# A change to a kernel

A Trainium2 kernel in raw Bass. Each change is traced through the code before it is run; then its result is given, and at the end why.

## The inputs

From the reference program:

~~~python
D_MODEL = 1024
BATCH = 1
SEQ = 512
DEPTH = 2
HEAD_DIM = 64
N_HEADS = 16
DIL_WINDOWS = (128, 512, 2048)
DIL_RATES = (1, 4, 16)
N_DIL = 3
N_KV_HEADS = 2
CMP_STRIDE = 16
CMP_LEN = 32
CMP_HIDDEN = 128
SEL_BLOCK = 64
N_SELECT = 16
SLIDE_WINDOW = 512
D_FF = 2816
Q_BLOCK = 128
ROPE_THETA = 10000.0
EPS = 1e-6
DEPTH_2 = 1
D_MIX = D_MODEL
D_LRU = D_MIX // 2
D_CONV = D_MIX - D_LRU
LRU_HEADS = 8
LRU_HEAD_DIM = D_LRU // LRU_HEADS
LRU_CONV_WIDTH = 4
LRU_C = 8.0
LRU_A_MIN = 0.9
LRU_A_MAX = 0.999
CONV_GROUPS = 8
CONV_GROUP_DIM = D_CONV // CONV_GROUPS
CONF_KERNEL = 31
PEER_HEADS = 8
PEER_N_KEYS = 128
PEER_N_EXPERTS = PEER_N_KEYS ** 2
PEER_D_QUERY = 256
PEER_HALF = PEER_D_QUERY // 2
PEER_TOPK = 16
PEER_BLOCK = 128
_drawn_inputs = setup_inputs
def setup_inputs(seed=0):
    out = dict(first_inputs(seed))
    for name, value in second_inputs(seed + 1).items():
        if name != "x":
            out[name + "_2"] = value
    return out
def setup_inputs(seed=0):
    import zlib
    import numpy as np
    out = dict(_drawn_inputs(seed))
    spreads = {}
    factors = {'a_q_gain': 6.881,
     'a_k_gain': 7.149,
     'kv_norm_g': 4.644,
     'kv_k_gain': 8.0,
     'b_q_gain': 8.0,
     'lru_b_rg_2': 36.591,
     'lru_b_ig_2': 7.661,
     'conf_norm_g_2': 13.964,
     'conf_norm_b_2': 15.289,
     'beta_lru_2': 17.473,
     'beta_conv_2': 18.682,
     'ffn_norm_g_2': 15.642,
     'final_norm_g_2': 8.694,
     'mix_norm_g_2': 2.744}
    for name, (base, spread) in spreads.items():
        noise = np.random.default_rng([zlib.crc32(name.encode()), seed]).standard_normal(out[name].shape)
        drawn = base * np.exp(spread * noise) if base else spread * noise
        out[name] = __import__('jax').numpy.asarray(drawn.astype(out[name].dtype))
    for name, factor in factors.items():
        out[name] = (out[name] * factor).astype(out[name].dtype)
    return out
~~~

## The kernel

This version passes the check below. Parts that the changes do not touch are left out, as marked.

~~~python
import concourse.bass as bass
import numpy as np
from concourse import mybir
from contextlib import ExitStack
F32 = mybir.dt.float32
F32R = mybir.dt.float32r
BF16 = mybir.dt.bfloat16
U32 = mybir.dt.uint32
ALU = mybir.AluOpType
ACT = mybir.ActivationFunctionType
AX = mybir.AxisListType
P = 128
T = 512
D = 1024
# ... lines 15 to 17 left out
HD = 64
NH = 16
NEG = -1.0e30
EPS = 1e-6
SLAB = 2048
NB = T // P
# ... lines 24 to 39 left out
def scratch(k, ctx, name, shape, dt=F32):
    k.made += 1
    return ctx.enter_context(k.nc.sbuf_tensor(f"{name}_{k.made}", shape, dt))
def signals(k, ctx, prefix, names):
    made = {n: ctx.enter_context(k.nc.semaphore(prefix + n)) for n in names}
    ctx.callback(lambda: [k.nc.gpsimd.sem_clear(sem) for sem in made.values()])
    return made
# ... lines 47 to 84 left out
def mm3_moving(k, out, x_hi, x_lo, slot, col, n, start, stop):
    mm = k.nc.tensor.matmul
    hi, lo = k.whi[:, slot, col:col + n], k.wlo[:, slot, col:col + n]
    mm(out, x_hi, hi, start=start, stop=False)
    mm(out, x_hi, lo, start=False, stop=False)
    return mm(out, x_lo, hi, start=False, stop=stop)
# ... lines 91 to 93 left out
class Ada:
    def __init__(self, k, ctx, base, ring=ADA_RING):
# ... lines 96 to 115 left out
    def add(self, i, m):
        k, ve = self.k, self.k.nc.vector
        ve.wait_ge(self.slot_in[m % self.ring], 16 * (4 * i + self.loaded + m // self.ring + 1))
        slot = self.slots[m % self.ring]
        ve.scalar_tensor_tensor(slot, slot, 1.0, self.c, ALU.mult, ALU.mult,
                                accum_out=k.mod[:, bass.ds(16 * i + m + 8 * self.base, 1)]).then_inc(self.s["used"], 1)
    def columns(self, i, half):
        k, ve = self.k, self.k.nc.vector
        ve.wait_ge(self.s["used"], 16 * i + 8 * half + 8 + self.ring)
        at = bass.ds(16 * i + 8 * (half + self.base), KT)
# ... lines 126 to 129 left out
        k, ve = self.k, self.k.nc.vector
# ... lines 131 to 151 left out
        blk = ctx.enter_context(nc.Block(no_gpsimd_drain=True))
        @blk.sync
        def _(sp):
            sp.dma_start(k.h[:], d["x"]).then_inc(const, 16)
            sp.dma_start(k.cols[:], d["cols"]).then_inc(par_in, 16)
            sp.dma_start(k.ident[:], d["ident"]).then_inc(const, 16)
            load_slab(k, sp, 0, 0)
            load_slab(k, sp, 0, 1)
            sp.wait_ge(const, 32)
            sp.sem_inc(k.n["h"], KT)
        @blk.gpsimd
        def _(gp):
            ada.load_c(gp, d)
            for m in range(2 * KT):
                ada.load(gp, d, 0, m)
        @blk.scalar
        def _(act):
            ada.silu_c(act)
            for t in range(KT):
                norm_square(k, act, t, t, ring)
            norm_warm(k, act)
            norm_std(k, act)
            split_hi(k, 0, 0)
        @blk.tensor
        def _(pe):
            pe.sem_inc(k.slab_used, 2)
            pe.wait_ge(ones, 1)
            for t in range(KT):
                norm_sum(k, pe, t, ring)
# ... lines 181 to 208 left out
        last = k.nc.tensor.matmul(bank(k, SUM_BANK, 1, b), ring[:, n % 2, b * P:(b + 1) * P], k.ones[:, 0:1],
                                  start=n == 0 and b == 0, stop=n == KT - 1 and b == NB - 1)
# ... lines 211 to 217 left out
    V = k.nc.vector
# ... lines 219 to 225 left out
        last = k.nc.tensor.matmul(bank(k, rb, P, b * P), k.r4[:, 1, b:b + 1].to_broadcast([P, P]), k.ident[:],
                                  start=True, stop=True)
    last.then_inc(k.n["r"], 1)
def norm_high(k, act, stage, shift, between=None):
    for t in range(KT):
        act.wait_ge(k.n["scaled"], KT * k.heads + t + 1)
        k.nc.scalar.activation(k.xh[:, t, :], stage[:, t % 2, :], ACT.Identity,
                               bias=0.0 if shift is None else shift[:, t:t + 1]).then_inc(k.n["hi"], 1)
        if t == 2 and between:
            between()
def norm_low(k, ve, stage, gain, shift, rb, permuted=False, between=None):
    V = k.nc.vector
    ve.wait_ge(k.n["r"], k.heads + 1)
    def scaled(t):
        if t > 1:
            ve.wait_ge(k.n["lo"], KT * k.heads + t - 1)
        src, r, dst = k.h[:, t, :], bank(k, rb), stage[:, t % 2, :]
        if permuted:
            src = src.rearrange("p (m r) -> p r m", r=4)
            r = r.rearrange("p (m r) -> p r m", r=4)
            dst = dst.rearrange("p (r m) -> p r m", r=4)
        V.scalar_tensor_tensor(dst, src, gain[:, t:t + 1], r, ALU.mult, ALU.mult).then_inc(k.n["scaled"], 1)
# ... lines 248 to 258 left out
def stage_ffn(k, name, norm, gate, d=None, ada_base=None):
# ... lines 260 to 264 left out
    with ExitStack() as ctx:
# ... lines 266 to 273 left out
        blk = ctx.enter_context(nc.Block(no_gpsimd_drain=True))
# ... lines 275 to 281 left out
        def _(sp):
            two_step(sp, n_in + n_out, lambda i, c: load_slab(k, sp, i, c), f + 2)
        if ada:
            @blk.gpsimd
            def _(gp):
                ada.load_c(gp, d)
                with gp.Fori(0, 3) as i:
                    for m in range(2 * KT):
                        ada.load(gp, d, i, m)
# ... lines 291 to 310 left out
        def _(ve):
# ... lines 312 to 315 left out
            def up(i, c, it):
# ... lines 317 to 324 left out
                nc.vector.tensor_tensor(hl[:, bass.ds(2 * i + c, 1), :], sil[:, c % 2:c % 2 + 1, :],
                                        hh[:, bass.ds(2 * i + c, 1), :].bitcast(F32), ALU.subtract).then_inc(hid_lo, 1)
# ... lines 327 to 394 left out
def bank(k, b, n=T, at=0):
    return k.ps[:, b * T + at:b * T + at + n]
# ... lines 397 to 404 left out
def stage_project_dilated(k, d, hf, norm, qkT, vt, mask):
    nc = k.nc
    f = FIRST["qkv"] + 18 * hf
    with ExitStack() as ctx:
        def sb(name, shape, dt=F32):
            return scratch(k, ctx, name, shape, dt)
# ... lines 411 to 416 left out
        s = signals(k, ctx, "dp_", ("const", "proj", "sq", "var", "std", "chain", "freed", "rot", "tr", "trc", "tab", "kept"))
        blk = ctx.enter_context(nc.Block(no_gpsimd_drain=True))
# ... lines 419 to 424 left out
        def _(sp):
            sp.dma_start(rope[:], d["rope_perm"]).then_inc(s["const"], 16)
            sp.dma_start(gains[:], d["gains"][:, 0:6, :]).then_inc(s["const"], 16)
            if hf == 0:
                sp.dma_start(k.h_dram, k.h[:].rearrange("p k t -> p (k t)")).then_inc(s["kept"], 16)
                sp.dma_start(mask[:], d["mask_dil"]).then_inc(s["kept"], 16)
            two_step(sp, 18, lambda i, c: load_slab(k, sp, i, c), f + 2)
            if hf == 0:
                sp.wait_ge(s["kept"], 32)
# ... lines 434 to 440 stand in the diff
                        for r in range(NB):
                            if part == 0:
                                pe.wait_ge(s["freed"], 12 * g + 4 * c + r + 1)
                            for q in range(4):
# ... lines 445 to 452 stand in the diff
                        last.then_inc(k.slab_used, 1)
                        if part == 0 and c > 0:
                            for r in range(NB):
                                n = 8 * g + 4 * (c - 1) + r
                                pe.wait_ge(s["rot"], n + 1)
                                pe.wait_ge(s["trc"], n + 1)
                                for pair in range(4):
                                    last = nc.tensor.transpose(bank(k, 4 + r, P, pair * P),
                                                               rot[:, r, pair * P:(pair + 1) * P], k.ident[:])
# ... lines 462 to 473 stand in the diff
            if hf == 0:
                norm_high(k, act, rot, norm[1])
            with act.Fori(0, 3) as g:
                for c in range(3):
                    split_hi(k, 3 * g, f + 2 * c + 1)
                    if c > 0:
                        for r in range(NB):
                            act.wait_ge(s["tr"], 8 * g + 4 * (c - 1) + r + 5)
                            dst = qkT[:, c - 1, bass.ds(g, 1), :, r * P:(r + 1) * P].rearrange("p a h m -> p (a h) m")
                            nc.scalar.activation(dst, heads(bank(k, 4 + r), 4), ACT.Copy).then_inc(s["trc"], 1)
# ... lines 484 to 491 left out
        def _(ve):
            V = nc.vector
            ve.sem_inc(s["freed"], 4)
# ... lines 495 to 497 left out
            with ve.Fori(0, 3) as g:
                for c in range(3):
                    split_lo(k, 3 * g, f + 2 * c + 1)
                    split_lo(k, 3 * g, f + 2 * c + 2)
                    if c == 2:
                        for r in range(NB):
                            wait_proj(ve, g, c, r)
                            V.tensor_copy(vt[:, bass.ds(g, 1), r, :].rearrange("p a n -> p (a n)"),
                                          bank(k, r)).then_inc(s["freed"], 1)
# ... lines 507 to 514 left out
                    for r in range(NB):
# ... lines 516 to 521 left out
                        V.reciprocal(rinv[:], ss[:]).then_inc(s["chain"], 1)
                        ve.wait_ge(s["chain"], 3 * n + 2)
                        V.tensor_tensor(heads(t[:]), heads(bank(k, r)), rinv[:].unsqueeze(2).to_broadcast([P, 8, HD]),
                                        ALU.mult).then_inc(s["freed"], 1)
                        ve.wait_ge(s["freed"], 12 * g + 4 * c + r + 5)
                        rope_mul(V, heads(t[:]), heads(a[:]), heads(b[:]), tab[:, r, 0, :], tab[:, r, 1, :])\
                            .then_inc(s["chain"], 1)
                        ve.wait_ge(s["chain"], 3 * n + 3)
                        ve.wait_ge(s["tr"], n + 1)
                        V.tensor_tensor(rot[:, r, :], a[:], b[:], ALU.add).then_inc(s["rot"], 1)
                        ve.wait_ge(s["rot"], n + 1)
# ... lines 533 to 668 stand in the diff
    with ExitStack() as ctx:
        ring = scratch(k, ctx, "norm_ring", [P, 2, T])
        out = lambda m: bank(k, (m + SUM_BANK) % KT)
        s = signals(k, ctx, "op_", ("tr", "hi", "lo", "h_back", "y"))
        blk = ctx.enter_context(nc.Block(no_gpsimd_drain=True))
        o = k.h[:].rearrange("p k t -> p (k t)").rearrange("p (r n) -> p r n", r=NB)
        @blk.sync
        def _(sp):
            if attention:
                sp.wait_ge(s["tr"], KT)
            if attention or saved:
                sp.dma_start(k.h[:].rearrange("p k t -> p (k t)"), k.h_dram).then_inc(s["h_back"], 16)
            for c in range(4):
                load_slab(k, sp, 0, f + 2 + c)
        @blk.tensor
        def _(pe):
            for kt in range(KT if attention else 0):
                for r in range(NB):
                    last = nc.tensor.transpose(bank(k, kt, P, r * P), o[:, r, kt * P:(kt + 1) * P], k.ident[:])
                last.then_inc(s["tr"], 1)
# ... lines 689 to 703 left out
        def _(act):
            for kt in range(KT if attention else 0):
                act.wait_ge(s["tr"], kt + 1)
                nc.scalar.activation(k.xh[:, kt, :], bank(k, kt), ACT.Copy).then_inc(s["hi"], 1)
# ... lines 708 to 716 left out
        def _(ve):
# ... lines 718 to 721 left out
            for c in range(4):
                split_lo(k, 0, f + 1 + c)
                for half in range(2):
                    m = 2 * c + half
                    ve.wait_ge(*((k.slab_used, f + c + 3) if half else (s["y"], c + 1)))
                    if (attention or saved) and m == 0:
                        ve.wait_ge(s["h_back"], 16)
                    h, y = k.h[:, m, :], out(m)
                    if permuted:
                        h, y = h.rearrange("p (m r) -> p r m", r=NB), heads(y, NB)
                    if gate is None:
                        nc.vector.tensor_tensor(h, y, h, ALU.add).then_inc(k.n["h"], 1)
                    else:
                        nc.vector.scalar_tensor_tensor(h, y, gate[:, m:m + 1], h, ALU.mult, ALU.add)\
# ... lines 736 to 738 left out
def stage_dilated(k, d, norm, gate):
    nc = k.nc
    with ExitStack() as ctx:
        qkT = scratch(k, ctx, "qkT", [P, 2, 3, 4, T], F32)
        vt = scratch(k, ctx, "v_tok", [P, 3, NB, T], F32)
        mask = scratch(k, ctx, "mask_dil", [P, 9, P], F32)
# ... lines 745 to 751 stand in the diff
    NC = 31
    with ExitStack() as ctx:
        def sb(name, shape, dt=F32):
            return scratch(k, ctx, name, shape, dt)
# ... lines 756 to 762 left out
        st = sb("kv_st", [P, 2, 8])
        kT, vn = sb("nsa_kT", [HD, 2, 2, T]), sb("nsa_v", [P, 2, NB, P])
        kcT, vc = sb("nsa_kcT", [HD, 2, 31]), sb("nsa_vc", [31, 2, HD])
        s = signals(k, ctx, "kv_", ("const", "ct", "hid", "sq", "std", "kt", "win", "red", "var", "rinv", "tn", "gn", "mul", "rot",
              "freed", "ph1", "tr", "ph2", "trc", "kc", "vc", "kept"))
        blk = ctx.enter_context(nc.Block(no_gpsimd_drain=True))
        def tok(c0, n):
            return k.ps[:].rearrange("p (b n) -> p b n", b=8)[:, 0:NB, c0:c0 + n]
        k2 = k.ps[0:NC, 7 * T:7 * T + 2 * HD].rearrange("p (h d) -> p h d", h=2)
        @blk.sync
        def _(sp):
            for dst, src in ((w1[:], d["phi_w1"]), (w2[:], d["phi_w2"]), (pos[:], d["cmp_pos"]),
                             (rope[:], d["rope_nat"]), (gains[:], d["gains"][:, 7:10, :])):
                sp.dma_start(dst, src).then_inc(s["const"], 16)
            for c in range(3):
                load_slab(k, sp, 0, f + 2 + c)
            sp.wait_ge(s["freed"], 2)
            sp.dma_start(k.kv_dram["vn"], vn[:]).then_inc(s["kept"], 16)
            sp.wait_ge(s["kt"], 4)
            sp.dma_start(k.kv_dram["kT"], kT[:]).then_inc(s["kept"], 16)
            sp.wait_ge(s["vc"], 1)
            sp.dma_start(k.kv_dram["vc"], vc[:]).then_inc(s["kept"], 16)
            sp.wait_ge(s["kc"], 1)
            sp.dma_start(k.kv_dram["kcT"], kcT[:]).then_inc(s["kept"], 16)
            sp.wait_ge(s["kept"], 64)
        @blk.tensor
        def _(pe):
# ... lines 790 to 797 left out
            for c in (1, 2):
                slab_ready(k, 0, f + c)
                if c == 2:
                    pe.wait_ge(s["freed"], 1)
# ... lines 802 to 823 left out
                last.then_inc(s["tr"], 1)
# ... lines 825 to 836 left out
        def _(act):
            norm_high(k, act, ct, mod[1], lambda: split_hi(k, 0, f + 1))
            act.wait_ge(k.slab_used, f + 3)
            nc.scalar.activation(ct[:], k.ps[:, 4 * T:6 * T].rearrange("p (i t) -> p i t", i=2),
                                 ACT.Copy).then_inc(s["ct"], 1)
            split_hi(k, 0, f + 2)
            for c in (1, 2):
# ... lines 844 to 847 left out
                nc.scalar.activation(st[:, 0, :], st[:, 0, :], ACT.Sqrt).then_inc(s["std"], 1)
# ... lines 849 to 853 left out
                act.wait_ge(s["tr"], c)
# ... lines 855 to 867 left out
        def _(ve):
# ... lines 869 to 872 left out
            blocks = ct[:].rearrange("p i (c l) -> p i l c", l=16)
            for i in range(2):
                for part in range(2):
                    for odd in range(2):
                        for h in range(2):
                            src = slice(HD * h, HD * h + HD)
# ... lines 879 to 904 left out
                V.tensor_copy(vn[:, c - 1, :, :], tok(P, P)).then_inc(s["freed"], 1)
# ... lines 906 to 921 left out
def stage_project_nsa(k, d, norm, qT, gates, rs, kk, kc, vz, vcb):
    nc = k.nc
    f = FIRST["wq"]
    with ExitStack() as ctx:
        def sb(name, shape, dt=F32):
            return scratch(k, ctx, name, shape, dt)
# ... lines 928 to 934 left out
        kT, kcp = sb("nq_kT", [HD, 2, 2, T]), sb("nq_kcp", [HD, 2, 32])
        s = signals(k, ctx, "nq_", ("zero", "keys", "keys_hi", "keys_lo", "const", "proj", "sq", "red", "var", "std", "freed", "mul",
              "q", "tr", "trc", "tab", "wgh", "wgl", "gates", "gT", "gtr", "gcopy", "kept"))
        blk = ctx.enter_context(nc.Block(no_gpsimd_drain=True))
# ... lines 939 to 941 left out
        def _(sp):
# ... lines 943 to 948 left out
            blocks = vz[:, HD:HD + 16 * P].rearrange("p (n a d) -> p n a d", a=2, d=HD)
# ... lines 950 to 960 left out
        def _(gp):
            nc.gpsimd.memset(kcp[:], 0.0).then_inc(s["zero"], 1)
            nc.gpsimd.memset(vcb[:], 0.0).then_inc(s["zero"], 1)
            nc.gpsimd.memset(vz[:, 0:16 * P].rearrange("p (n a d) -> p n a d", a=2, d=HD)[:, :, 0, :], 0.0).then_inc(s["zero"], 1)
            nc.gpsimd.memset(vz[:, 16 * P:16 * P + HD], 0.0).then_inc(s["zero"], 1)
# ... lines 966 to 1012 left out
        def _(act):
            def copies(c):
                for n in range(8 * c, 8 * c + 8):
                    r, i = divmod(n - 8 * c, 2)
                    act.wait_ge(s["tr"], n + 1)
                    nc.scalar.activation(qT[:, i, 4 * c:4 * c + 4, r * P:(r + 1) * P], heads(bank(k, 4 + n % 4), 4),
                                         ACT.Copy).then_inc(s["trc"], 1)
# ... lines 1020 to 1077 left out
                    ve.sem_inc(s["freed"], 1)
# ... lines 1079 to 1086 left out
def stage_attend_nsa(k, d, qT, gates, rs, kk, kc, vz, vcb):
    nc = k.nc
    NC, G, PAIRS = 32, 2 * NH, NH // 2
    with ExitStack() as ctx:
        def sb(name, shape, dt=F32):
            return scratch(k, ctx, name, shape, dt)
        qs = sb("na_q", [P, 4, 2, T], F32R)
        sm = sb("na_sm", [P, 4, 10 * P])
        smc = sb("na_smc", [P, 2, NB, 2, NC])
        ptc = sb("na_ptc", [2 * NC, 2, T])
        causal, mcmp = sb("na_causal", [P, T]), sb("na_cmp", [P, NB, NC])
        mx, ng, den = sb("na_mx", [P, 4, NB]), sb("na_ng", [P, 4, NB]), sb("na_den", [P, 4, NB])
        rd, w = sb("na_rd", [P, 2, NB]), sb("na_w", [P, 2, NB])
        mc, dc, rc, wc = (sb("na_" + n, [P, NB, 2]) for n in ("mc", "dc", "rc", "wc"))
        pt = k.h[:].rearrange("p k t -> p (k t)")
# ... lines 1102 to 1104 left out
        blk = ctx.enter_context(nc.Block(no_gpsimd_drain=True))
# ... lines 1106 to 1122 left out
        def queries(h):
            own, other = slice(HD * (h % 2), HD * (h % 2) + HD), slice(HD - HD * (h % 2), P - HD * (h % 2))
            return own, other, qT[own, :, h // 2, :]
        @blk.sync
        def _(sp):
            sp.dma_start(causal[:], d["mask_causal"]).then_inc(s["const"], 16)
            sp.dma_start(mcmp[:], d["mask_cmp"]).then_inc(s["const"], 16)
        @blk.gpsimd
        def _(gp):
            for h in range(1, NH):
                own, _, src = queries(h)
                if h >= 4:
                    gp.wait_ge(s["s"], item(2 * (h - 4) + 1, 3) + 1)
                    gp.wait_ge(s["s"], item_c((h - 4) // 2) + 1)
                nc.gpsimd.tensor_copy(qs[own, h % 4, :, :], src).then_inc(s["qhi"], 1)
        @blk.tensor
        def _(pe):
            def scores(g, b):
# ... lines 1141 to 1167 left out
            def turn(g, c):
                if c == 0:
                    pe.wait_ge(s["scaled"], g + 1)
                    pe.wait_ge(s["scaled3"], g + 1)
                to = room(chunk(g, c))
                for kb, at in CHUNKS[c]:
                    for b in range(kb, NB):
                        src = span(b)[0] + kb * P
                        last = nc.tensor.transpose(bank(k, to, P, at + (b - kb) * P), sm[:, g % 4, src:src + P], k.ident[:])
                last.then_inc(s["tr"], 1)
# ... lines 1178 to 1234 left out
            def exps(g, b):
                at, n = span(b)
                if b == 0:
                    act.wait_ge(s["neg"], g + 1)
                A(sm[:, g % 4, at:at + n], sm[:, g % 4, at:at + n], ACT.Exp, scale=rs[:, b, g // 2:g // 2 + 1], bias=ng[:, g % 4, b:b + 1],
                  accum_out=den[:, g % 4, b:b + 1]).then_inc(s["exp"], 1)
# ... lines 1241 to 1401 left out
    V = k.nc.vector
# ... lines 1403 to 1413 left out
        blk = ctx.enter_context(nc.Block(no_gpsimd_drain=True))
        @blk.sync
        def _(sp):
            two_step(sp, 8, lambda i, c: load_slab(k, sp, i, c), f + 2)
# ... lines 1418 to 1493 left out
        blk = ctx.enter_context(nc.Block(no_gpsimd_drain=True))
        @blk.sync
        def _(sp):
            sp.dma_start(gones[:], d["group_ones"]).then_inc(s["const"], 16)
# ... lines 1498 to 1565 left out
        blk = ctx.enter_context(nc.Block(no_gpsimd_drain=True))
        @blk.sync
        def _(sp):
            sp.dma_start(wgt[:], d["lru_w"]).then_inc(s["const"], 16)
        @blk.tensor
        def _(pe):
            pe.wait_ge(s["const"], 16)
            pe.wait_ge(s["tap"], 16)
            for dr in range(2):
                if dr == 1:
                    pe.wait_ge(s["gate"], 8)
                for j in range(2):
                    for t in range(4):
                        nc.tensor.matmul(bank(k, 4 * j + t), wgt[:, dr, j, t, :], xc[:, t, :], start=True, stop=True)\
                            .then_inc(s["mm"], 1)
# ... lines 1581 to 1647 left out
                V.tensor_scalar(th[:], hb[:], -1.0, 0.0, ALU.mult, ALU.max).then_inc(s["one"], 1)
# ... lines 1649 to 1673 left out
        blk = ctx.enter_context(nc.Block(no_gpsimd_drain=True))
        @blk.scalar
        def _(act):
            for t in (0, 1, 4, 5, 2, 6):
                nc.scalar.activation(sq[:, t, :], y[:, t, :], ACT.Square).then_inc(s["sq"], 1)
            act.wait_ge(s["mean"], 1)
            nc.scalar.activation(r8[:, 0, :], r8[:, 0, :], ACT.Sqrt).then_inc(s["std"], 1)
            for t in range(KT):
                act.wait_ge(s["scaled"], t + 1)
                nc.scalar.activation(k.xh[:, t, :], sq[:, t, :], ACT.Copy).then_inc(s["hi"], 1)
        @blk.gpsimd
        def _(gp):
            for t in BY_POOL:
                nc.gpsimd.tensor_tensor(sq[:, t, :], y[:, t, :], y[:, t, :], ALU.mult).then_inc(s["pool_sq"], 1)
        @blk.tensor
        def _(pe):
            pe.wait_ge(s["sum"], len(ADDS))
            for n in range(2 * NB):
                last = nc.tensor.matmul(k.ps[:, n:n + 1], sums[:, n // NB, (n % NB) * P:(n % NB + 1) * P],
                                        k.ones[:, 0:1], start=True, stop=True)
            last.then_inc(s["all"], 1)
            pe.wait_ge(s["r8"], 1)
            for n in range(2 * NB):
                last = nc.tensor.matmul(bank(k, 1 + n // NB, P, (n % NB) * P), r8[:, 1, n:n + 1].to_broadcast([P, P]),
                                        k.ident[:], start=True, stop=True)
            last.then_inc(s["rinv"], 1)
# ... lines 1700 to 1719 left out
            def low(t):
                ve.wait_ge(s["hi"], t + 1)
                V.tensor_tensor(k.xl[:, t, :], sq[:, t, :], k.xh[:, t, :].bitcast(F32), ALU.subtract)
# ... lines 1723 to 1739 left out
TD = NBD * P
ROWS = 4
# ... lines 1742 to 1753 left out
def stage_peer(k, d, norm, out):
# ... lines 1755 to 1757 left out
    with ExitStack() as ctx:
        def into(stack):
            return lambda name, shape, dt=F32: scratch(k, stack, name, shape, dt)
        sb = into(ctx)
# ... lines 1762 to 1765 left out
        rows, x_tok = sb("ph_rows", [P, ROWS, D]), sb("ph_x", [P, D])
# ... lines 1767 to 1803 left out
        blk = ctx.enter_context(nc.Block(no_gpsimd_drain=True))
# ... lines 1805 to 1912 left out
        def scores(pe, i, c):
            pe.wait_ge(s["qc"], 2 * i + c + 1)
            if not (isinstance(i, int) and 2 * i + c < 1):
                pe.wait_ge(s["sc"], 2 * i + c)
            for half in range(2):
                for r in range(NB):
                    last = nc.tensor.matmul(bank(k, 4 + half, P, r * P), qt[:, c % 2, half, r * P:(r + 1) * P],
                                            keys[:, bass.ds(4 * i + 2 * c + half, 1), :].rearrange("p a n -> p (a n)"),
                                            start=True, stop=True)
            last.then_inc(s["smm"], 1)
# ... lines 1923 to 1940 left out
        def values(pe, h, j, first=False, final=False):
# ... lines 1942 to 2011 left out
        def _(act):
            A = nc.scalar.activation
# ... lines 2014 to 2020 left out
            def exps(i, c):
                act.wait_ge(s["sub"], 2 * i + c + 1)
                A(ex[:], diff[:], ACT.Exp).then_inc(s["ex"], 1)
# ... lines 2024 to 2131 left out
        def _(ve):
# ... lines 2133 to 2225 left out
            def dot(turns, i, n):
                row_ready(turns, i, n)
                row = rows[:, n % ROWS, :]
                V.scalar_tensor_tensor(row, row, 1.0, x_tok[:], ALU.mult, ALU.mult,
                                       accum_out=dots[:, bass.ds(turns * ROWS * i + n, 1)]).then_inc(s["row_used"], 1)
# ... lines 2231 to 2262 left out
            ve.sem_inc(s["chained"], 1)
# ... lines 2264 to 2267 left out
            ve.wait_ge(s["st"], 3)
# ... lines 2269 to 2322 left out
            def add(n):
# ... lines 2324 to 2329 left out
                V.tensor_tensor(h_tok[:, r, :], h_tok[:, r, :], k.ps[:, 2 * r * T:2 * (r + 1) * T], ALU.add).then_inc(s["sum"], 1)
            def finish(n):
# ... lines 2332 to 2335 left out
                V.reciprocal(fin[:, 2, r:r + 1], fin[:, 1, r:r + 1]).then_inc(s["rinv"], 1)
# ... lines 2337 to 2348 left out
def constants(np):
# ... lines 2350 to 2353 left out
    rope = np.stack([np.concatenate([c, c], 1), np.concatenate([-s, s], 1)], 1)
    m = np.arange(P)
    dist = 4 * (m[:, None, None] - m[None, None, :]) - (np.arange(7) - 3)[None, :, None]
    band = np.where((dist >= 0) & (dist <= 128), 0.0, NEG)
    diff = m[:, None] - m[None, :]
    rate4 = np.where(diff >= 0, 0.0, NEG)
    rate16 = np.where((diff >= 0) & (diff % 4 == 0), 0.0, NEG)
    t = np.arange(T).reshape(NB, P).T
    ends = np.arange(32) * 16 + 31
    return dict(
        rope_perm=rope.reshape(P, 4, 2, HD), rope_nat=rope.reshape(NB, P, 2, HD).transpose(1, 0, 2, 3),
        mask_dil=np.concatenate([band, rate4[:, None], rate16[:, None]], 1),
        mask_causal=np.concatenate([np.zeros((P, 384)), rate4], 1),
        mask_cmp=np.where((ends[None, None, :] <= t[:, :, None]) & (np.arange(32) < 31), 0.0, NEG),
        iota=np.broadcast_to(np.arange(P, dtype=f), (P, P)),
        group_ones=np.kron(np.eye(2), np.ones((HD, HD))),
    )
def lru_blocks(np, a):
    w = np.zeros((P, 2, 2, 4, P), np.float32)
    for j, name in enumerate(("lru_w_rg_2", "lru_w_ig_2")):
        src = np.asarray(a[name], np.float32)[0].reshape(2, 4, 2, HD, HD)
        for h in range(2):
            w[HD * h:HD * h + HD, :, j, :, HD * h:HD * h + HD] = src[:, :, h].transpose(2, 0, 1, 3)
    return w
def more_layouts(np, a):
    f = np.float32
    gains = np.concatenate([a["a_q_gain"][0], a["a_k_gain"][0], a["b_q_gain"], a["kv_k_gain"]], 0).astype(f)
    out = constants(np)
    out.update(
        gains=np.broadcast_to(gains[None], (P, 10, HD)),
        keys=np.asarray(a["peer_sub_keys_2"], f).reshape(16, P, P).transpose(2, 0, 1),
        lru_w=lru_blocks(np, a),
        w_gate=np.asarray(a["b_w_qg"][0][:, 1024:], f).reshape(KT, P, 48).transpose(1, 0, 2),
# ... lines 2387 to 2395 left out
def build(nc, d, out):
# ... lines 2397 to 2399 left out
    with ExitStack() as ctx:
        def sb(name, shape, dt=F32):
            return ctx.enter_context(nc.sbuf_tensor(name, shape, dt))
# ... lines 2403 to 2405 left out
        k.gate = sb("gate", [P, 48])
        k.ident = sb("ident", [P, P])
# ... lines 2408 to 2411 left out
        k.xh = sb("x_hi", [P, KT, T], F32R)
        k.xl = sb("x_lo", [P, KT, T], F32R)
        k.raw = sb("raw", [P, 2, SLAB])
        k.whi = sb("w_hi", [P, 2, SLAB], F32R)
        k.wlo = sb("w_lo", [P, 2, SLAB], F32R)
        k.ps = ctx.enter_context(nc.psum_tensor("ps", [P, 8 * T], F32))
        k.raw_in = [ctx.enter_context(nc.semaphore(f"raw_in{s}")) for s in range(2)]
        k.mini_in = [ctx.enter_context(nc.semaphore(f"mini_in{s}")) for s in range(ADA_RING)]
        k.init_in = [ctx.enter_context(nc.semaphore(f"init_in{s}")) for s in range(2 * KT)]
        k.c_in = ctx.enter_context(nc.semaphore("c_in"))
        k.hi_in = ctx.enter_context(nc.semaphore("hi_in"))
        k.raw_free = ctx.enter_context(nc.semaphore("raw_free"))
        k.slab_used = ctx.enter_context(nc.semaphore("slab_used"))
        k.norms = k.heads = 0
        k.n = {n: ctx.enter_context(nc.semaphore("norm_" + n)) for n in
               ("h", "sq", "summed", "mean", "std", "r4", "r", "scaled", "hi", "lo")}
        k.w_dram = d["slabs"]
        k.h_dram = nc.dram_tensor("h_dram", [P, KT * T], F32).ap()
        k.kv_dram = {n: nc.dram_tensor(f"{n}_dram", shape, F32).ap() for n, shape in (
            ("kT", [HD, 2, 2, T]), ("vn", [P, 2, NB, P]), ("kcT", [HD, 2, 31]), ("vc", [31, 2, HD]))}
        k.act_dram = nc.dram_tensor("act_dram", [64, P, 2 * TD], F32).ap()
        k.g_dram = nc.dram_tensor("gate_dram", [TD // 32, P, P * 32], F32).ap()
        def ga(l, s):
            return k.gain[:, 24 * l + 8 * s:24 * l + 8 * s + 8], k.mod[:, shift_of(l, s):shift_of(l, s) + 8]
        def gt(l, s):
            return k.gate[:, 24 * l + 8 * s:24 * l + 8 * s + 8]
        stages = [
            lambda: stage_init(k, d),
# ... lines 2440 to 2451 left out
def layouts(np, x, c, norm_g, w_ada, b_ada, ffn_w_in, ffn_w_out, a_w_qkv, a_q_gain, a_k_gain, a_w_o, kv_norm_g,
# ... lines 2453 to 2466 left out
    def put(name, a, at=0):
# ... lines 2468 to 2495 left out
    a = dict(
        x=np.asarray(x, f)[0].T.reshape(KT, P, T).transpose(1, 0, 2),
        cols=np.concatenate([cols[n] for n in COLS], 1),
        ident=np.eye(P, dtype=f), c_rows=np.broadcast_to(np.asarray(c, f), (P, D)), w_ada=np.concatenate(ada, 0), slabs=slabs,
# ... lines 2500 to 2513 left out
~~~

## The check

Each version is built for the chip and then run in the instruction-level simulator with its race detector on. The run must end, and the outputs must be finite and agree with the reference within bounds. A version can fail by a data race, a semaphore race, a deadlock, NaN or inf, wrong values, a read of memory that it has not written, or a refusal by the build. The simulator fills memory that was never written with NaN and refuses most reads of bytes that still belong to an earlier tile.

## Change 1, to the kernel above

~~~diff
--- before.py
+++ after.py
@@ -434,7 +434,11 @@
         @blk.tensor
         def _(pe):
             pe.sem_inc(s["tr"], 4)
-            def group(g, first=False):
+            def tokens(x, kt, r, blocks):
+                if blocks:
+                    return x[:, kt, :].rearrange("p (r i m) -> p i r m", r=NB, i=NB)[:, r]
+                return x[:, kt, r * P:(r + 1) * P]
+            def group(g, first=False, blocks=False):
                 for c in range(3):
                     for part in range(2):
                         slab_ready(k, 3 * g, f + 2 * c + part)
@@ -445,8 +449,8 @@
                                 kt = 4 * part + q
                                 if first and c == 0 and r == 0:
                                     norm_tile(k, pe, kt)
-                                last = mm3_moving(k, bank(k, r), k.xh[:, kt, r * P:(r + 1) * P],
-                                                  k.xl[:, kt, r * P:(r + 1) * P], (f + part) % 2, q * T, T,
+                                last = mm3_moving(k, bank(k, r), tokens(k.xh, kt, r, blocks and c == 2),
+                                                  tokens(k.xl, kt, r, blocks and c == 2), (f + part) % 2, q * T, T,
                                                   kt == 0, kt == KT - 1)
                             if part == 1 and r < NB - 1:
                                 last.then_inc(s["proj"], 1)
@@ -462,12 +466,9 @@
                                 last.then_inc(s["tr"], 1)
             if hf == 0:
                 norm_spread(k, pe, SUM_BANK)
-                group(0, True)
-                with pe.Fori(0, 2) as g:
-                    group(g + 1)
-            else:
-                with pe.Fori(0, 3) as g:
-                    group(g)
+            group(0, hf == 0, True)
+            with pe.Fori(0, 2) as g:
+                group(g + 1)
         @blk.scalar
         def _(act):
             act.sem_inc(s["trc"], 4)
@@ -533,136 +534,177 @@
     k.heads += hf == 0
 def stage_attend_dilated(k, d, hf, qkT, vt, mask):
     nc = k.nc
+    U = 4 * NB
     with ExitStack() as ctx:
         def sb(name, shape, dt=F32):
             return scratch(k, ctx, name, shape, dt)
         W = 6 * P
-        qs = sb("da_q", [P, 2, 3, T])
-        sm = sb("da_sm", [P, 2, W])
-        pt = sb("da_pt", [P, 2, W])
-        st = sb("da_st", [P, 4, 6])
-        o = k.h[:].rearrange("p k t -> p (k t)").rearrange("p (r n) -> p r n", r=NB)
-        s = signals(k, ctx, "da_", ("turn", "staged", "scores", "mx", "masked", "exp", "tr", "ptc", "pv", "rden", "o", "zero", "first0", "first1"))
+        sm = sb("da_sm", [P, 3, 2, W])
+        pt0 = sb("da_pt0", [P, 2, NB, NB, HD])
+        pt1 = sb("da_pt1", [P, 2, 2, 2 * P])
+        mx, ng = sb("da_mx", [P, 3, 2, 2]), sb("da_ng", [P, 3, 2])
+        den, w = sb("da_den", [P, 3, 2]), sb("da_w", [P, 3, 2])
+        kept = k.h[:].rearrange("p k t -> p (k t)").bitcast(F32R).rearrange("p (a k t) -> p a k t", a=2, k=4)
+        s = signals(k, ctx, "da_", ("s", "max", "maxed", "neg", "exp", "w", "scaled", "tr", "copied", "pv", "pv0", "high", "o", "back"))
         blk = ctx.enter_context(nc.Block(no_gpsimd_drain=True))
-        sp0 = lambda v: (v % 2) * 2 * T
-        H = W // 2
-        def queries(h2, hp):
-            rows = slice(HD * h2, HD * h2 + HD)
-            return rows, qkT[rows, 0, :, bass.ds(hp, 1), :].rearrange("p g a t -> p g (a t)")
-        @blk.gpsimd
-        def _(gp):
-            nc.gpsimd.memset(qs[HD:P, 0], 0.0).then_inc(s["zero"], 1)
-            nc.gpsimd.memset(qs[0:HD, 1], 0.0).then_inc(s["zero"], 1)
-            gp.sem_inc(s["staged"], 2)
-            with gp.Fori(1, 4) as hp:
-                for h2 in range(2):
-                    gp.wait_ge(s["scores"], 8 * hp + 4 * (h2 + 1))
-                    rows, src = queries(h2, hp)
-                    nc.gpsimd.tensor_copy(qs[rows, h2, :, :], src).then_inc(s["staged"], 1)
+        def rows(h2):
+            return slice(HD * h2, HD * h2 + HD)
+        def out_hi(p):
+            return kept[:, 0, p, :] if hf == 0 else k.xh[:, 4 + p, :]
+        def out_lo(p):
+            return kept[:, 1, p, :] if hf == 0 else k.xl[:, 4 + p, :]
+        @blk.sync
+        def _(sp):
+            if hf == 1:
+                for a, x in ((0, k.xh), (1, k.xl)):
+                    sp.dma_start(x[:, 0:4, :].rearrange("p k t -> p (k t)").bitcast(F32),
+                                 k.h[:, 4 * a:4 * a + 4, :].rearrange("p k t -> p (k t)")).then_inc(s["back"], 16)
+                sp.wait_ge(s["back"], 32)
         @blk.tensor
         def _(pe):
-            pe.sem_inc(s["scores"], 8)
-            pe.sem_inc(s["tr"], 4)
-            pe.sem_inc(s["pv"], 2)
-            pe.wait_ge(s["zero"], 2)
-            pe.wait_ge(s["first0"], 1)
-            pe.wait_ge(s["first1"], 1)
-            with pe.Fori(0, 4) as hp:
-                def scores(v):
-                    h2, rq = divmod(v, NB)
-                    pe.wait_ge(s["staged"], 2 * hp + h2 + 1)
-                    pe.wait_ge(s["masked"], 8 * hp + v + 1)
-                    for g in range(3):
-                        kT = qkT[:, 1, g, bass.ds(hp, 1), :].rearrange("p a t -> p (a t)")
-                        if g > 0:
-                            kT = qkT[:, 1, g, bass.ds(hp, 1), rq * P:(rq + 1) * P].rearrange("p a t -> p (a t)")
-                        at, n = (0, T) if g == 0 else (T + (g - 1) * P, P)
-                        last = nc.tensor.matmul(k.ps[:, sp0(v) + at:sp0(v) + at + n], qs[:, h2, g, rq * P:(rq + 1) * P],
-                                                kT, start=True, stop=True)
-                    last.then_inc(s["scores"], 1)
-                def transposes(v):
-                    pe.wait_ge(s["exp"], 8 * hp + v + 1)
-                    for half in range(2):
-                        pe.wait_ge(s["ptc"], 16 * hp + 2 * v + half + 1)
-                        for j in range(3):
-                            last = nc.tensor.transpose(bank(k, 4 + half, P, j * P),
-                                                       sm[:, v % 2, half * H + j * P:half * H + (j + 1) * P], k.ident[:])
-                        last.then_inc(s["tr"], 1)
-                def values(v):
-                    h2, rq = divmod(v, NB)
-                    pe.wait_ge(s["ptc"], 16 * hp + 2 * v + 4)
-                    pe.wait_ge(s["o"], 8 * hp + v + 3)
-                    for j in range(6):
-                        g, r = (0, j) if j < 4 else (j - 3, rq)
-                        last = nc.tensor.matmul(bank(k, 6 + v % 2, HD), pt[:, v % 2, j * P:(j + 1) * P],
-                                                vt[:, g, r, bass.ds(hp * P + h2 * HD, HD)], start=j == 0, stop=j == 5)
-                    last.then_inc(s["pv"], 1)
-                scores(0)
-                for v in range(8):
-                    if v < 7:
-                        scores(v + 1)
-                    transposes(v)
-                    if v > 0:
-                        values(v - 1)
-                values(7)
+            def scores(u):
+                p, rq = divmod(u, NB)
+                if u:
+                    pe.wait_ge(s["maxed"], 2 * u)
+                for g in range(3):
+                    for h2 in range(2):
+                        q = qkT[rows(h2), 0, g, p, rq * P:(rq + 1) * P]
+                        if g == 0:
+                            to = bank(k, 2 * h2)
+                            keys = qkT[rows(h2), 1, g, p, :].rearrange("p (r i m) -> p i r m", r=NB, i=NB)
+                        else:
+                            to = bank(k, 2 * h2 + 1, P, (g - 1) * P)
+                            keys = qkT[rows(h2), 1, g, p, rq * P:(rq + 1) * P]
+                        last = nc.tensor.matmul(to, q, keys, start=True, stop=True)
+                        if g == 2:
+                            last.then_inc(s["s"], 1)
+            def turn(u, h2, half):
+                v = 2 * u + h2
+                if half == 0:
+                    pe.wait_ge(s["scaled"], v + 1)
+                if v:
+                    pe.wait_ge(s["copied"], 3 * v - 2 if half == 0 else 3 * v)
+                for j in range(3):
+                    at = (3 * half + j) * P
+                    last = nc.tensor.transpose(bank(k, 4 + half, P, j * P), sm[:, u % 3, h2, at:at + P], k.ident[:])
+                last.then_inc(s["tr"], 1)
+            def values(u, h2):
+                p, rq = divmod(u, NB)
+                v = 2 * u + h2
+                pe.wait_ge(s["copied"], 3 * v + 3)
+                if rq == 0 and p:
+                    pe.wait_ge(s["o"], 2 * p - 1 + h2)
+                for g in (1, 2):
+                    last = nc.tensor.matmul(bank(k, 6 + h2, P, rq * P), vt[:, g, rq, p * P:(p + 1) * P],
+                                            pt1[:, u % 2, h2, (g - 1) * P:g * P], start=rq == 0 and g == 1, stop=False)
+                last.then_inc(s["pv"], 1)
+            def values0(p, h2):
+                out = bank(k, 6 + h2).rearrange("p (r m) -> p r m", r=NB)
+                for i in range(NB):
+                    at = min(32 * i, HD)
+                    last = nc.tensor.matmul(out[:, :, at:at + HD], vt[:, 0, i, p * P:(p + 1) * P],
+                                            pt0[:, h2, i, :, :], start=False, stop=i == NB - 1)
+                last.then_inc(s["pv0"], 1)
+            scores(0)
+            scores(1)
+            for u in range(U):
+                turn(u, 0, 0)
+                turn(u, 0, 1)
+                if u + 2 < U:
+                    scores(u + 2)
+                turn(u, 1, 0)
+                turn(u, 1, 1)
+                for h2 in range(2):
+                    values(u, h2)
+                    if u % NB == NB - 1:
+                        values0(u // NB, h2)
         @blk.scalar
         def _(act):
-            act.sem_inc(s["ptc"], 2)
-            rows, src = queries(1, 0)
-            nc.scalar.activation(qs[rows, 1, :, :], src, ACT.Copy).then_inc(s["first1"], 1)
-            with act.Fori(0, 4) as hp:
-                def exps(v):
-                    act.wait_ge(s["masked"], 8 * hp + v + 3)
-                    act.wait_ge(s["o"], 8 * hp + v + 1)
-                    nc.scalar.activation(sm[:, v % 2, :], sm[:, v % 2, :], ACT.Exp, scale=HD ** -0.5,
-                                         bias=st[:, v % 4, 2:3], accum_out=st[:, v % 4, 3:4]).then_inc(s["exp"], 1)
-                def copies(v):
-                    act.wait_ge(s["pv"], 8 * hp + v + 1)
-                    for half in range(2):
-                        act.wait_ge(s["tr"], 16 * hp + 2 * v + half + 5)
-                        nc.scalar.activation(pt[:, v % 2, half * H:(half + 1) * H], bank(k, 4 + half, H), ACT.Copy)\
-                            .then_inc(s["ptc"], 1)
-                for v in range(8):
-                    exps(v)
-                    if v > 0:
-                        copies(v - 1)
-                copies(7)
+            A = nc.scalar.activation
+            def exps(u, h2):
+                act.wait_ge(s["neg"], 2 * u + h2 + 1)
+                A(sm[:, u % 3, h2, :], sm[:, u % 3, h2, :], ACT.Exp, scale=HD ** -0.5, bias=ng[:, u % 3, h2:h2 + 1],
+                  accum_out=den[:, u % 3, h2:h2 + 1]).then_inc(s["exp"], 1)
+            def copies(u, h2):
+                p, rq = divmod(u, NB)
+                v = 2 * u + h2
+                act.wait_ge(s["tr"], 2 * v + 1)
+                if rq == 0 and p:
+                    act.wait_ge(s["pv0"], 2 * p - 1 + h2)
+                A(pt0[:, h2, 0:3, rq, :], k.ps[:, 4 * T:4 * T + 480].rearrange("p (i m) -> p i m", i=3)[:, :, 0:HD], ACT.Copy)\
+                    .then_inc(s["copied"], 1)
+                act.wait_ge(s["tr"], 2 * v + 2)
+                A(pt0[:, h2, 3, rq, :], bank(k, 5, HD, HD), ACT.Copy).then_inc(s["copied"], 1)
+                if u > 1:
+                    act.wait_ge(s["pv"], v - 3)
+                A(pt1[:, u % 2, h2, :], bank(k, 5, 2 * P, P), ACT.Copy).then_inc(s["copied"], 1)
+            def high(p, h2):
+                act.wait_ge(s["pv0"], 2 * p + h2 + 1)
+                A(out_hi(p)[rows(h2)], k.ps[rows(h2), (6 + h2) * T:(7 + h2) * T], ACT.Copy).then_inc(s["high"], 1)
+            if hf == 1:
+                act.wait_ge(s["back"], 32)
+            for h2 in range(2):
+                exps(0, h2)
+            for u in range(U):
+                for h2 in range(2):
+                    if u + 1 < U:
+                        exps(u + 1, h2)
+                    if u % NB == 0 and u:
+                        high(u // NB - 1, h2)
+                    copies(u, h2)
+            for h2 in range(2):
+                high(U // NB - 1, h2)
         @blk.vector
         def _(ve):
             V = nc.vector
-            ve.sem_inc(s["masked"], 2)
-            ve.sem_inc(s["o"], 4)
-            rows, src = queries(0, 0)
-            V.tensor_copy(qs[rows, 0, :, :], src).then_inc(s["first0"], 1)
-            with ve.Fori(0, 4) as hp:
-                def masked(v):
-                    rq = v % NB
-                    ve.wait_ge(s["scores"], 8 * hp + v + 9)
-                    ve.wait_ge(s["tr"], 16 * hp + 2 * v + 2)
-                    ve.sem_inc(s["turn"], 1)
-                    V.tensor_tensor_reduce(out=sm[:, v % 2, 0:T], in0=k.ps[:, sp0(v):sp0(v) + T],
-                                           in1=mask[:, 3 - rq:7 - rq, :].rearrange("p a m -> p (a m)"), scale=1.0,
-                                           scalar=-3e38, op0=ALU.add, op1=ALU.max, accum_out=st[:, v % 4, 0:1])
-                    V.tensor_tensor_reduce(out=sm[:, v % 2, T:W], in0=k.ps[:, sp0(v) + T:sp0(v) + W],
-                                           in1=mask[:, 7:9, :].rearrange("p a m -> p (a m)"), scale=1.0,
-                                           scalar=-3e38, op0=ALU.add, op1=ALU.max, accum_out=st[:, v % 4, 1:2])\
-                        .then_inc(s["mx"], 1)
-                    ve.wait_ge(s["mx"], 8 * hp + v + 1)
-                    V.tensor_scalar(st[:, v % 4, 2:3], st[:, v % 4, 0:1], st[:, v % 4, 1:2], -HD ** -0.5,
-                                    ALU.max, ALU.mult).then_inc(s["masked"], 1)
-                def output(v):
-                    h2, rq = divmod(v, NB)
-                    ve.wait_ge(s["pv"], 8 * hp + v + 3)
-                    V.reciprocal(st[:, v % 4, 4:5], st[:, v % 4, 3:4]).then_inc(s["rden"], 1)
-                    ve.wait_ge(s["rden"], 8 * hp + v + 1)
-                    V.tensor_scalar(o[:, rq, bass.ds(hp * P + (hf * T + h2 * HD), HD)], bank(k, 6 + v % 2, HD),
-                                    st[:, v % 4, 4:5], None, ALU.mult).then_inc(s["o"], 1)
-                for v in range(8):
-                    masked(v)
-                    if v > 1:
-                        output(v - 2)
-                output(6)
-                output(7)
+            def maxima(u, h2):
+                rq = u % NB
+                v = 2 * u + h2
+                ve.wait_ge(s["s"], v + 1)
+                if u > 2:
+                    ve.wait_ge(s["tr"], 2 * (v - 6) + 2)
+                band = mask[:, 3 - rq:7 - rq, :].rearrange("p r (i m) -> p i r m", i=NB)
+                blocks = lambda ap: ap.rearrange("p (i r m) -> p i r m", i=NB, r=NB)
+                V.tensor_tensor_reduce(out=blocks(sm[:, u % 3, h2, 0:T]), in0=blocks(bank(k, 2 * h2)), in1=band, scale=1.0,
+                                       scalar=-3e38, op0=ALU.add, op1=ALU.max, accum_out=mx[:, u % 3, h2, 0:1])\
+                    .then_inc(s["max"], 1)
+                V.tensor_tensor_reduce(out=sm[:, u % 3, h2, T:W], in0=bank(k, 2 * h2 + 1, 2 * P),
+                                       in1=mask[:, 7:9, :].rearrange("p a m -> p (a m)"), scale=1.0,
+                                       scalar=-3e38, op0=ALU.add, op1=ALU.max, accum_out=mx[:, u % 3, h2, 1:2])\
+                    .then_inc(s["maxed"], 1)
+                ve.wait_ge(s["max"], v + 1)
+                ve.wait_ge(s["maxed"], v + 1)
+                V.tensor_scalar(ng[:, u % 3, h2:h2 + 1], mx[:, u % 3, h2, 0:1], mx[:, u % 3, h2, 1:2], -HD ** -0.5,
+                                ALU.max, ALU.mult).then_inc(s["neg"], 1)
+            def scaled(u, h2):
+                v = 2 * u + h2
+                ve.wait_ge(s["exp"], v + 1)
+                V.reciprocal(w[:, u % 3, h2:h2 + 1], den[:, u % 3, h2:h2 + 1]).then_inc(s["w"], 1)
+                ve.wait_ge(s["w"], v + 1)
+                V.tensor_scalar(sm[:, u % 3, h2, :], sm[:, u % 3, h2, :], w[:, u % 3, h2:h2 + 1], None, ALU.mult)\
+                    .then_inc(s["scaled"], 1)
+            def low(p, h2):
+                ve.wait_ge(s["high"], 2 * p + h2 + 1)
+                V.tensor_tensor(out_lo(p)[rows(h2)], k.ps[rows(h2), (6 + h2) * T:(7 + h2) * T],
+                                out_hi(p)[rows(h2)].bitcast(F32), ALU.subtract).then_inc(s["o"], 1)
+            if hf == 1:
+                ve.wait_ge(s["back"], 32)
+            for u in range(2):
+                for h2 in range(2):
+                    maxima(u, h2)
+            for h2 in range(2):
+                scaled(0, h2)
+            for u in range(U):
+                for h2 in range(2):
+                    if u + 2 < U:
+                        maxima(u + 2, h2)
+                for h2 in range(2):
+                    if u % NB == 0 and u:
+                        low(u // NB - 1, h2)
+                    if u + 1 < U:
+                        scaled(u + 1, h2)
+            for h2 in range(2):
+                low(U // NB - 1, h2)
 def stage_out_projection(k, name, gate, permuted=False, attention=True, saved=False):
     nc = k.nc
     f = FIRST[name]
@@ -745,7 +787,7 @@
         for hf in range(2):
             stage_project_dilated(k, d, hf, norm, qkT, vt, mask)
             stage_attend_dilated(k, d, hf, qkT, vt, mask)
-    stage_out_projection(k, "awo", gate, permuted=True)
+    stage_out_projection(k, "awo", gate, permuted=True, attention=False, saved=True)
 def stage_shared_kv(k, d, mod):
     nc = k.nc
     f = FIRST["wkv"]
~~~

### Trace

1. The diff in order.
- Projection: `tokens` gives the stationary operand another column order; `group` gets `blocks`, used at c == 2.
- `hf == 1` now unrolls group 0 as well, followed by `Fori(0, 2)`.
- Attention scratch: `qs`, `pt`, `st` and `o` go; `sm` has 3 slots; `pt0`, `pt1`, `mx`, `ng`, `den`, `w` are new; `kept` is a view of `k.h`. The semaphores are renamed.
- The gpsimd block goes. A sync block copies `k.h` into `xh`/`xl` tiles 0..3 for hf 1.
- PE: scores in banks 0..3, transposes in 4 and 5, values in 6 and 7 with transposed output.
- ACT and DVE are rewritten to match.
- The out projection is called with `attention=False, saved=True`.

2. Token order. `"p (r i m) -> p i r m"` followed by `[:, r]` gives for block i the columns r·128+32i+m, shape [P,4,32]. So `vt[:, 0, i]` holds, on partition 32r+m, residue r, position 32i+m. The scores of g 0 read keys through the same rearrange, so block i of bank 2·h2 is in (r, m) order, and its transpose has those keys on its partitions. Both sides agree. `blocks` is true only for group 0 and c == 2, which is V; groups 1 and 2 keep r·128+m, as scores g 1 and 2 do. The stationary operand has two free dims, within the three that the instruction forms carry.

3. Group 0 for hf 1: `first` is False, so no `norm_tile`. The thresholds for g = 0, then g+1 = 1, 2 equal those of the old `Fori(0, 3)`. `xh` must still hold the norm output: attention hf 0 writes `kept`, not `xh`. It does.

4. Band mask. `mask[:, 3-rq:7-rq]` at r has dist 4(m−m')+(rq−r). Allowed m−m' lies in 0..32 (33 gives at least 129). For block i the queries are 32i..32i+63. `at = min(32*i, HD)` gives 0, 32, 64, 64. The ACT copy reads 480 columns as 3×160, first 64: starts 0, 160, 320, which are 128i+32i; all below 384, so written. Block 3 sits at bank 5 column 0, copied from 64. The dropped columns are exp of about −1e30 scaled, exactly 0. The mask view is [P,4,4,32], three free dims, taken here as legal, unchecked.

5. Do the accumulation bits work? Bank 6+h2: at rq 0, g 1 `start` clears the bank on all four quadrants. rq 0 g 2 adds. rq 1 g 1 has no start on columns 128..255, whose bits are clear, so it overwrites. After rq 3 all 512 columns are set, then `values0` adds i = 0..3. That is the first idiom of the Trainium skill's PSUM page. The output has both heads' features on partitions; only `rows(h2)` is read, which are that head's V columns.

6. Row tiles: K = 64 at partitions 0 and 64. The skill forbids different row tiles in one bank. h2 = 0 uses banks 0, 1 and h2 = 1 uses 2, 3. `q` and `keys` share start partitions. `s` is attached to the g 2 matmul of each head; matmuls complete in program order, so banks 2·h2 and 2·h2+1 are finished then.

7. Score banks back: `scores(u)` waits `maxed` 2u. u = 1: 2, both heads of u 0. u = 15: 30. `maxed` sits on the second reduce; the first one, reading bank 2·h2, precedes it on the strict FIFO DVE queue. Does FIFO prove its completion? The skill calls the DRAIN a start gap: the next operation does not start until the pipe empties, which places the first reduce's PSUM reads before the second one starts. This is WAR on reads already consumed, not the read-after-write that the skill warns of. The old code's `mx` on the second reduce also covered the first one's accumulator. For the real read-after-write, `ng` waits both `max` and `maxed` at v+1.

8. `sm` slots: `maxima(u)` for u > 2 waits `tr` 2(v−6)+2. u = 3, h2 = 0: v = 6, needs 2, both halves of v 0. u = 15, h2 = 1: v = 31, 52, which is v' = 25. `den` slot: exps(3) waits `neg`, made after scaled(0) in DVE order. `ng` slot: exp(0) was awaited by scaled(0) before maxima(3). `w` has its own wait at v+1.

9. Transposes: half 0 waits `copied` 3v−2, the first copy of v−1; half 1 waits 3v. v = 1: 1 and 3. v = 31: 91 and 93. ACT reads bank 4 after `tr` 2v+1 while PE writes bank 5, then bank 5 after 2v+2. No shared bank.

10. `pt1`: slot u%2, `pv` ≥ v−3. u = 2, h2 = 0: v = 4, needs 1, values(0,0). u = 15, h2 = 1: 28, values(13,1). `pt0`: at rq 0 waits `pv0` 2p−1+h2; p = 1, h2 = 0 needs 1. Values read after `copied` 3v+3, and for `values0` at u = 3 all four rq copies are in.

11. Output banks: `high` waits `pv0` 2p+h2+1, `low` waits `high`, and values at the next p wait `o` 2p−1+h2. ACT and DVE never read bank 6+h2 together. `low` has one PSUM and one SBUF input, with `rows(h2)` on every operand.

12. Is there a cycle at u = 4? PE turn(4,0) needs scaled(4,0), from DVE trip 3. scores(6) needs `maxed` 12, from maxima(5), trip 3. DVE maxima(6) then runs; its `tr` is of u 3. ACT exps(5,0), high(0,0) (`pv0` 1, PE trip 3), copies(4,0). DVE low(0,0), scaled(5,0) (exp done). ACT exps(5,1), high(0,1), copies(4,1). DVE low(0,1). PE values(4,0) needs `o` 1 and values(4,1) needs 2; neither low depends on them. No cycle. The start: scores(1) needs `maxed` 2, given by maxima(0). The tail: u = 15 skips maxima, exps and scaled; the last high and low follow values0(3,·), on which nothing later waits.

13. Buffers for output: feature tile was hf·4+hp, now `kept` tile p for hf 0 and `4 + p` for hf 1; columns rq·128+m as before. For hf 1 the sync block moves h tiles 0..3 into `xh`, 4..7 into `xl`, with F32 on both sides, so no cast on HWDGE. ACT and DVE wait `back` 32, the full sum of two DMAs. `k.h` was saved to `h_dram` in projection hf 0 with `kept` 32 awaited. The out projection reloads it under `attention or saved` and DVE waits `h_back`; the `tr` wait goes together with the transposes. Its remaining PE and ACT lines are left out. Whether a builder check objects to F32R operands brought by a DMA typed F32 is not stated by the Trainium skill; the bits were rounded by ACT and DVE.

14. Space: old scratch 12288+6144+6144+96 = 24672 bytes; new 18432+8192+4096+120 = 30840. With `qkT` 49152, `vt` 24576, `mask` 4608 and six 16384 persistent buffers: 207480 of about 212,800. `ident` 512 and `gate` 192 make 208184, leaving about 4,600 for `cols`, `gain`, `mod`, `ones` and small columns, whose sizes are mostly left out. `gain` holds 56 columns and `mod` 160, 224 and 640 bytes. It likely fits but cannot be closed.

15. Weighing: every counted wait closes and the layouts agree. The riskiest new access is `values0` accumulating with `start=False` across bank 6+h2, closed by `start=rq == 0 and g == 1`. What remains are the thin space margin and the F32R copy by DMA. The forecast is a pass.

Verdict before the run: it passes the check (chance of passing: 80 in 100).

### Result

The version was refused by the build.

~~~text
AssertionError: matmul: the stationary operand (lhsT) lowers to [[4096, 128], [128, 4], [1, 32]], which must be a [K, M] pattern with exactly one free dimension (got 3 dims including the partition dim); slice or rearrange lhsT so its free dims merge (the compiler back end: "RHS AP can only have one free dimension")
  line 434, in stage_project_dilated: @blk.tensor
  line 469, in _: group(0, hf == 0, True)
  line 452, in group: last = mm3_moving(k, bank(k, r), tokens(k.xh, kt, r, blocks and c == 2),
  line 88, in mm3_moving: mm(out, x_hi, hi, start=start, stop=False)
~~~

## Trying a fix

The builder rejects the stationary operand of the first `mm` in `mm3_moving`: [[4096, 128], [128, 4], [1, 32]] has two free dimensions, one is allowed. Line 452 is reached from `group(0, hf == 0, True)` at c == 2, where `tokens` takes columns r·128+32i+m for one block i. The 128 comes from r, the 1 from m, and neither folds into the other, so step 2's limit of three was wrong for a stationary operand. The `blocks` branch of `tokens` set it off. A repair can make both orders single-step. Time order 4j+r does: a residue is 128 columns at step 4, a 32-position block 128 adjacent columns. So `norm_low` has to stop permuting, and the g 0 keys and band mask must take the order (m, r) that V then has. Permuted copies of `xh` and `xl` would need 32 KiB. The printed attention matmuls have single-step stationary operands.

~~~diff
--- before.py
+++ after.py
@@ -241,8 +241,4 @@
             ve.wait_ge(k.n["lo"], KT * k.heads + t - 1)
         src, r, dst = k.h[:, t, :], bank(k, rb), stage[:, t % 2, :]
-        if permuted:
-            src = src.rearrange("p (m r) -> p r m", r=4)
-            r = r.rearrange("p (m r) -> p r m", r=4)
-            dst = dst.rearrange("p (r m) -> p r m", r=4)
         V.scalar_tensor_tensor(dst, src, gain[:, t:t + 1], r, ALU.mult, ALU.mult).then_inc(k.n["scaled"], 1)
     scaled(0)
@@ -437,6 +433,6 @@
             def tokens(x, kt, r, blocks):
                 if blocks:
-                    return x[:, kt, :].rearrange("p (r i m) -> p i r m", r=NB, i=NB)[:, r]
-                return x[:, kt, r * P:(r + 1) * P]
+                    return x[:, kt, r * P:(r + 1) * P]
+                return x[:, kt, :].rearrange("p (m r) -> p r m", r=NB)[:, r]
             def group(g, first=False, blocks=False):
                 for c in range(3):
@@ -572,5 +568,5 @@
                         if g == 0:
                             to = bank(k, 2 * h2)
-                            keys = qkT[rows(h2), 1, g, p, :].rearrange("p (r i m) -> p i r m", r=NB, i=NB)
+                            keys = qkT[rows(h2), 1, g, p, :].rearrange("p (r m) -> p m r", r=NB)
                         else:
                             to = bank(k, 2 * h2 + 1, P, (g - 1) * P)
@@ -664,6 +660,6 @@
                 if u > 2:
                     ve.wait_ge(s["tr"], 2 * (v - 6) + 2)
-                band = mask[:, 3 - rq:7 - rq, :].rearrange("p r (i m) -> p i r m", i=NB)
-                blocks = lambda ap: ap.rearrange("p (i r m) -> p i r m", i=NB, r=NB)
+                band = mask[:, 3 - rq:7 - rq, :].rearrange("p r m -> p m r")
+                blocks = lambda ap: ap.rearrange("p (m r) -> p m r", r=NB)
                 V.tensor_tensor_reduce(out=blocks(sm[:, u % 3, h2, 0:T]), in0=blocks(bank(k, 2 * h2)), in1=band, scale=1.0,
                                        scalar=-3e38, op0=ALU.add, op1=ALU.max, accum_out=mx[:, u % 3, h2, 0:1])\
~~~

Both branches of `tokens` now lower to one free dimension, step 4 or step 1. Scores, mask, `sm` and V of group 0 share time order, so block i has key 4m+r on its partitions; query columns, semaphore counts and space stay as they were. Risks: a left-out caller of `norm_low` or its left-out remainder may depend on the permutation, and the refusal may have hidden a fault in the new attention, the F32R copy by DMA or the thin space. Chance of passing: 72 in 100.

The patched version passed the check.

The run confirms that the build accepts both forms of `tokens` and that the group 0 keys, band mask and V agree in time order; the patched version was not run on a chip. The patch cures the fault and keeps all that the change set out to do, giving up the permuted store in `norm_low`, whose `permuted` argument the printed lines no longer use. In its place the stationary operands of every product but the V of group 0 now take their columns at step 4. That its left-out callers could spare that store was a guess, which the pass bears out. The four edits were tested only together.

## Why change 1 failed

The rule that decides the case comes from the message: a stationary operand may have one free dimension. Two free dimensions with counts above 1 fold into one only where the outer step equals the inner count times the inner step, here 32·1 = 32. Before the change the slice `k.xh[:, kt, r * P:(r + 1) * P]` was a single run of step 1 and count 128, which kept these lines legal.

On a chip. The build refuses this version, so no program exists and nothing reaches a chip.

The trace in hindsight. Step 2 went wrong: "The stationary operand has two free dims, within the three that the instruction forms carry." It counted the dimensions correctly, then applied one allowance to every operand without asking what the stationary one may be. Step 15 then named the accumulation in bank 6+h2 as the riskiest access and left `tokens` out of the ranking.

Step 4 took the mask view with three free dimensions as legal. The build stopped before that operand, and the patched version gives it two, so neither run shows whether the form with three would be refused.

Step 7 leaned on the DRAIN as a start gap and passed over the warning on the Trainium skill's VectorE page that a next operation that is not held starts earlier. The patched version keeps that wait and passed, so the check does not object to it.

The accumulation in bank 6+h2, the F32R copy by DMA and the thin space, which step 15 weighed, all passed in the patched version.

To carry over. When a rearranged view becomes a matmul's `lhsT`, write out its [step, count] pairs after indexing and check that the free dimensions merge into one; a view accepted as the moving operand proves nothing for the stationary one.
